# Handshake semaphores of the looped main phase in a row-wise cosine-similarity kernel, merged into one completion count per operand

A Trainium2 kernel in Tile, reviewed for correctness before it was run.

## The reference

~~~python
import numpy as np
def setup_inputs():
    return {
        "x": np.random.randn(8192, 8192).astype(np.float32),
        "y": np.random.randn(8192, 8192).astype(np.float32),
    }
def reference(x: np.ndarray, y: np.ndarray) -> np.ndarray:
    x_norm = np.linalg.norm(x, axis=1, keepdims=True)
    y_norm = np.linalg.norm(y, axis=1, keepdims=True)
    return np.sum(x * y, axis=1) / (x_norm.squeeze() * y_norm.squeeze() + 1e-8)
import numpy as _np_drawn
_drawn = setup_inputs
def setup_inputs():
    _np_drawn.random.seed(166764961)
    return _drawn()
~~~

## The kernel before

This version failed with a data race:

~~~text
RaceCondition: Single-core race (core 0)
READ(side_64) without proper synchronization with prior op WRITE(side_64) which is DVE instruction #1, but this READ is only synchronized with DVE instructions through #0.
Prior Instruction I-191 : DVE TensorCopy out=[dt.float32@side_64_set:[[4096, 128], [1, 4096]]] in=[dt.float32@slot0_61_set+12288:[[16384, 128], [1, 4096]]] 
Current Instruction I-195 : DVE TENSOR_TENSOR_REDUCE out=[dt.float32@side_64_set:[[4096, 128], [1, 4096]], dt.float32@gsum_67_set:R[DVE_tmp_548][[180, 128], [1, 1]]] in=[dt.float32@side_64_set:[[4096, 128], [1, 4096]], dt.float32@slot1_62_set+12288:[[16384, 128], [1, 4096]], 0, 1] isa_opcode=174 verify=True op_name=TENSOR_TENSOR_REDUCE rd1_en=True subdim=0 shape=CustomDveShape.TTSS imm2=0.0 row=1 perf_max=0 stateful=False 
~~~

~~~python
from contextlib import ExitStack
import concourse.bass as bass
import concourse.tile as tile
from concourse import bass_utils, mybir
from concourse._compat import with_exitstack
FP32 = mybir.dt.float32
U8 = mybir.dt.uint8
ALU = mybir.AluOpType
ACTF = mybir.ActivationFunctionType
AX = mybir.AxisListType
EPS = 1e-8
XX, YY, XY = 0, 1, 2
def first_load_and_last_wait(nc):
    blocks = nc.m.functions[0].blocks
    body = next(b for b in blocks if any(i.opcode == "DMACopy" for i in b.instructions))
    loads = [i for i in body.instructions if i.opcode == "DMACopy"][:2]
    assert not any(i.sync_info.on_wait for i in loads)
    opening = blocks[0]
    head = list(opening.instructions)
    at = 1 + next(n for n, i in enumerate(head)
                  if i.opcode == "ISA" and i.engine == loads[0].engine)
    body.instructions = [i for i in body.instructions if i.name not in {k.name for k in loads}]
    opening.instructions = head[:at] + loads + head[at:]
    closing = blocks[-1]
    for b in blocks:
        waits = [i for i in b.instructions
                 if i.sync_info and any(
                     "stored" in (w.ant_name or "") for w in i.sync_info.on_wait)]
        if waits:
            b.instructions = [i for i in b.instructions if i.name not in {w.name for w in waits}]
            closing.instructions = waits + list(closing.instructions)
class Queue:
    def __init__(self, engine, sem):
        self.engine, self.sem, self.count, self.seen = engine, sem, 0, {}
    def wait(self, *marks):
        need = {}
        for sem, n in marks:
            if self.seen.get(id(sem), 0) < n:
                need[id(sem)] = (sem, max(n, need.get(id(sem), (sem, 0))[1]))
        for key, (sem, n) in need.items():
            self.engine.wait_ge(sem, n)
            self.seen[key] = n
    def done(self, ins):
        ins.then_inc(self.sem, 1)
        self.count += 1
        return self.sem, self.count
@with_exitstack
def kernel_body(
    ctx: ExitStack,
    tc: tile.TileContext,
    x: bass.AP,
    y: bass.AP,
    out: bass.AP,
):
    nc = tc.nc
    nc.at_finalize(first_load_and_last_wait)
    P = nc.NUM_PARTITIONS
    n_rows, K = x.shape
    nt = n_rows // P
    NB, SLOTS = 4, 3
    G = (nt - NB) // 2
    R = G // SLOTS
    SIDE, BANK, VJUNK = 4096, 512, 3072
    CUT = 2 * K - SIDE
    HEAD = 16
    xg = x[0:G * 2 * P, :].rearrange("(r a p j) k -> r a p (j k)", a=SLOTS, p=P, j=2)
    yg = y[0:G * 2 * P, :].rearrange("(r a p j) k -> r a p (j k)", a=SLOTS, p=P, j=2)
    xv = x.rearrange("(t p) k -> t p k", p=P)
    yv = y.rearrange("(t p) k -> t p k", p=P)
    PIECES = [
        [("x", 8192, "A"), ("y", 8192, "A")],
        [("x", 8192, "A"), ("y", 8192, "A")],
        [("x", 8192, "A"), ("y", 4736, "A"), ("y", 3456, "A")],
        [("x", 3968, "A"), ("y", 3200, "A"), ("x", 2176, "A"), ("y", 640, "V"),
         ("y", 1024, "A"), ("y", 1280, "A"), ("x", 896, "A"), ("y", 896, "A"),
         ("x", 768, "A"), ("y", 384, "A"), ("y", 384, "A"), ("x", 384, "V"),
         ("y", 384, "A")],
    ]
    sb = ctx.enter_context(tc.tile_pool(name="sb", bufs=1))
    ps = ctx.enter_context(tc.tile_pool(name="ps", bufs=1, space=bass.MemoryType.PSUM))
    slots = [sb.tile([P, 2 * K], FP32, name=f"slot{s}") for s in range(SLOTS)]
    side = ps.tile([P, SIDE], FP32, name="side")
    junk = sb.tile([P, K], U8, name="junk")
    vjunk = sb.tile([P, VJUNK], U8, name="vjunk")
    gsum = sb.tile([P, 3, R, 2 * SLOTS], FP32, name="gsum")
    gnorm = sb.tile([P, 2, 2 * G], FP32, name="gnorm")
    gden = sb.tile([P, 2 * G], FP32, name="gden")
    gpart = sb.tile([P, R, SLOTS], FP32, name="gpart")
    bsum = sb.tile([P, 3, NB], FP32, name="bsum")
    bnorm = sb.tile([P, 2, NB], FP32, name="bnorm")
    bden = sb.tile([P, NB], FP32, name="bden")
    base = sb.tile([P, 3], FP32, name="base")
    fin = sb.tile([P, 1], FP32, name="fin")
    ident = sb.tile([P, P], FP32, name="ident")
    dummy = sb.tile([P, 1], FP32, name="dummy")
    orow = sb.tile([G, P, 2], FP32, name="orow")
    dots = sb.tile([NB, P], FP32, name="dots")
    orl = sb.tile([NB, P], FP32, name="orl")
    def sem(name):
        return tc.alloc_semaphore(name)
    first = sem("first")
    landed = [sem(f"landed{s}") for s in range(SLOTS)]
    for_act, for_dve = sem("for_act"), sem("for_dve")
    squared, x_squared, y_squared, dotted, used = (
        sem(n) for n in ("squared", "x_squared", "y_squared", "dotted", "used"))
    act, dve, pe, pool = (
        Queue(e, sem(n)) for e, n in (
            (nc.scalar, "act"), (nc.vector, "dve"), (nc.tensor, "pe"), (nc.gpsimd, "pool")))
    sp = Queue(nc.sync, None)
    def take(engine, s, n=1):
        engine.wait_ge(s, n).then_inc(s, -n)
    def square(src, acc, into=junk):
        return nc.scalar.activation(out=into, in_=src, func=ACTF.Square, accum_out=acc)
    def dot(a, b, acc, into, init=0.0):
        return nc.vector.tensor_tensor_reduce(
            out=into, in0=a, in1=b, scale=1.0, scalar=init, op0=ALU.mult, op1=ALU.add,
            accum_out=acc)
    def load(src, m):
        return nc.sync.dma_start(out=slots[m % SLOTS], in_=src).then_inc(landed[m % SLOTS], 16)
    again = [*landed, for_act, for_dve, squared, x_squared, y_squared, dotted]
    class Piece:
        def __init__(self, b, n):
            self.which, self.w, self.engine = PIECES[b][n]
            before = [q for q in PIECES[b][:n] if q[0] == self.which]
            self.i, a = len(before), sum(q[1] for q in before)
            half = slots[b % SLOTS]
            xs, ys = half[:, a:a + self.w], half[:, K + a:K + a + self.w]
            self.x, self.src = xs, xs if self.which == "x" else ys
            self.dram = (xv if self.which == "x" else yv)[nt - NB + b, :, a:a + self.w]
            self.mark = (again.pop() if again and b == NB - 1 else sem(f"piece{b}_{n}"), 16)
    pieces = [[Piece(b, n) for n in range(len(PIECES[b]))] for b in range(NB)]
    with tc.tile_critical():
        nc.sync.dma_start(out=slots[0][0:HEAD], in_=xg[0, 0, 0:HEAD]).then_inc(first, 16)
        nc.sync.dma_start(out=slots[0][HEAD:], in_=xg[0, 0, HEAD:]).then_inc(landed[0], 16)
        load(yg[0, 0], 1)
        load(xg[0, 1], 2)
        with nc.sync.Fori(0, R - 1) as r:
            for m in range(SLOTS, 3 * SLOTS):
                g, src = m // 2, (yg if m % 2 else xg)
                take(nc.sync, used)
                load(src[r + g // SLOTS, g % SLOTS], m)
        for m in range(2 * G - 3, 2 * G):
            sp.wait((used, m - 2 * G + SLOTS + 1))
            g, src = m // 2, (yg if m % 2 else xg)
            load(src[g // SLOTS, g % SLOTS], m)
        nc.tensor.wait_ge(first, 16)
        with nc.tensor.Fori(0, R):
            for m in range(2 * SLOTS):
                take(nc.tensor, landed[m % SLOTS], 16)
                if m % 2:
                    take(nc.tensor, x_squared)
                nc.tensor.sem_inc(for_act, 1)
                nc.tensor.sem_inc(for_dve, 1)
                if m % 2:
                    take(nc.tensor, dotted)
                    take(nc.tensor, y_squared)
                    nc.tensor.sem_inc(used, 1)
        nc.scalar.memzero(dummy).then_inc(squared, 1)
        take(nc.scalar, squared)
        nc.scalar.sqrt(out=dummy, in_=dummy).then_inc(squared, 1)
        take(nc.scalar, squared)
        with nc.scalar.Fori(0, R) as r:
            for m in range(2 * SLOTS):
                s, q, c = slots[m % SLOTS], (YY if m % 2 else XX), m // 2 * 2
                take(nc.scalar, for_act)
                square(s[:, 0:K], gsum[:, q, r, c:c + 1]).then_inc(squared, 1)
                take(nc.scalar, squared)
                square(s[:, K:], gsum[:, q, r, c + 1:c + 2]).then_inc(
                    y_squared if m % 2 else x_squared, 1)
        with nc.vector.Fori(0, R) as r:
            for a in range(SLOTS):
                xt, yt, c = slots[2 * a % SLOTS], slots[(2 * a + 1) % SLOTS], 2 * a
                take(nc.vector, for_dve)
                nc.vector.tensor_copy(out=side, in_=xt[:, CUT:])
                take(nc.vector, for_dve)
                dot(xt[:, K:CUT], yt[:, K:CUT], gpart[:, r, a:a + 1], xt[:, K:CUT])
                dot(xt[:, 0:K], yt[:, 0:K], gsum[:, XY, r, c:c + 1], xt[:, 0:K]).then_inc(
                    used, 1)
                dot(side, yt[:, CUT:], gsum[:, XY, r, c + 1:c + 2], side).then_inc(dotted, 1)
        pool.done(nc.gpsimd.memset(ident, 0.0))
        pool.wait((pool.sem, 1))
        identity = pool.done(nc.gpsimd.affine_select(
            out=ident, in_=ident, compare_op=ALU.not_equal, fill=1.0, base=0,
            pattern=[[-1, P]], channel_multiplier=1))
        class Ring:
            def __init__(self, tile_, queue):
                self.tile, self.queue, self.at, self.live = tile_, queue, 0, []
            def room(self, w):
                if self.at + w > self.tile.shape[-1]:
                    self.at = 0
                a, self.at = self.at, self.at + w
                old = [k for k in self.live if k[0] < a + w and k[1] > a]
                self.live = [k for k in self.live if k not in old] + [(a, a + w, None)]
                self.queue.wait(*[k[2] for k in old])
                return self.tile[:, a:a + w]
            def done(self, ins):
                a, b, _ = self.live.pop()
                mark = self.queue.done(ins)
                self.live.append((a, b, mark))
                return mark
        manys = {}
        for b in range(NB):
            ny = sum(1 for q in pieces[b] if q.which == "y")
            if ny > 1:
                m = max(len(pieces[b]) - ny, ny - 1 if b == NB - 1 else ny)
                parts = sb.tile([P, 3, m], FP32, name=f"parts{b}")
                manys[b] = parts, pool.done(nc.gpsimd.memset(parts, 0.0))
        ring = {"A": Ring(junk, act), "V": Ring(vjunk, dve)}
        def denominator(norm, den, *marks):
            pool.wait(*marks)
            m = pool.done(nc.gpsimd.tensor_mul(out=den, in0=norm[:, 0], in1=norm[:, 1]))
            pool.wait(m)
            return pool.done(nc.gpsimd.tensor_scalar_add(out=den, in0=den, scalar1=EPS))
        def reciprocal(den, mark):
            dve.wait(mark)
            return dve.done(nc.vector.reciprocal(out=den, in_=den))
        def flat(t):
            return t.rearrange("p q r c -> p q (r c)")
        def take_slot(b):
            if b < SLOTS:
                sp.wait((used, SLOTS + 1 + b))
            else:
                sp.wait(*freed[b - SLOTS])
        freed = {}
        act_late = []
        stores = []
        last = NB - 1
        for b in range(NB):
            parts, m_zero = bsum[:, :, b:b + 1], None
            if b in manys:
                parts, m_zero = manys[b]
            take_slot(b)
            for p in pieces[b]:
                nc.sync.dma_start(out=p.src, in_=p.dram).then_inc(p.mark[0], 16)
            marks = []
            xmarks = []
            for n, p in enumerate(pieces[b]):
                chained = b == last and n == len(pieces[b]) - 1
                if not chained:
                    acc = parts[:, XX if p.which == "x" else YY, p.i:p.i + 1]
                    xy, init = parts[:, XY, p.i:p.i + 1], 0.0
                else:
                    dve.wait(*marks)
                    m_base = dve.done(nc.vector.tensor_reduce(
                        out=base, in_=parts, axis=AX.X, op=ALU.add))
                    acc, xy, init = fin, bsum[:, XY, b:b + 1], base[:, XY:XY + 1]
                zero = [m_zero] if m_zero else []
                if p.engine == "A":
                    act.wait(p.mark, *zero)
                    mk = ring["A"].done(square(p.src, acc, ring["A"].room(p.w)))
                else:
                    dve.wait(p.mark, *zero)
                    mk = ring["V"].done(dot(p.src, p.src, acc, ring["V"].room(p.w)))
                marks.append(mk)
                if p.which == "x":
                    xmarks.append((p.mark, mk))
                else:
                    over = p.w > VJUNK
                    dve.wait(p.mark, *zero, *[q[0] for q in xmarks],
                             *([q[1] for q in xmarks] if over else []),
                             *([m_base] if chained else []))
                    if over:
                        mk_dot = dve.done(dot(p.x, p.src, xy, p.x, init))
                    else:
                        mk_dot = ring["V"].done(
                            dot(p.x, p.src, xy, ring["V"].room(p.w), init))
                    marks.append(mk_dot)
                if chained:
                    m_fin, m_dot = mk, marks[-1]
                if b == last and n == 4:
                    act.wait(m_sum)
                    m_norm = act.done(nc.scalar.activation(
                        out=bnorm[:, :, 0:last], in_=bsum[:, 0:2, 0:last], func=ACTF.Sqrt))
                    m_den = denominator(bnorm[:, :, 0:last], bden[:, 0:last], m_norm)
                if b == last and n == 6:
                    m_den = reciprocal(bden[:, 0:last], m_den)
            if b in manys and b != last:
                dve.wait(*marks)
                m_sum = dve.done(nc.vector.tensor_reduce(
                    out=bsum[:, :, b:b + 1], in_=parts, axis=AX.X, op=ALU.add))
            freed[b] = marks
            if b == 0:
                act.wait(*[k for k in marks if k[0] is act.sem])
                m_norm = act.done(nc.scalar.activation(
                    out=gnorm, in_=flat(gsum)[:, 0:2], func=ACTF.Sqrt))
                m_g = denominator(gnorm, gden, m_norm)
                odd = gsum[:, XY].rearrange("p r (a j) -> p r a j", j=2)[:, :, :, 1]
                pool.wait(marks[-1])
                m_odd = pool.done(nc.gpsimd.tensor_add(out=odd, in0=odd, in1=gpart))
            if b == 1:
                m_g = reciprocal(gden, m_g)
                pool.wait(m_g, m_odd)
                m_g = pool.done(nc.gpsimd.tensor_mul(
                    out=gden, in0=flat(gsum)[:, XY], in1=gden))
                rows = []
                for j in range(2):
                    t = side[0:G, j * BANK:j * BANK + P]
                    pe.wait(identity, m_g)
                    mk = pe.done(nc.tensor.transpose(
                        out=t, in_=gden[:, j:2 * G:2], identity=ident))
                    act_late.append((t, mk, orow[:, :, j]))
                stored = (sem("stored_groups"), 16)
            if b == 2:
                for t, mk, into in act_late:
                    act.wait(mk)
                    rows.append(act.done(nc.scalar.copy(out=into, in_=t)))
                act.wait(*rows)
                nc.scalar.dma_start(
                    out=out[0:G * 2 * P].rearrange("(g q) -> g q", q=2 * P),
                    in_=orow.rearrange("g p j -> g (p j)")).then_inc(stored[0], 16)
        psl = [side[0:NB, j * BANK:j * BANK + P] for j in range(2, 4)]
        act.wait(m_base)
        m_xn = act.done(nc.scalar.activation(
            out=bnorm[:, 0, last:], in_=base[:, XX:XX + 1], func=ACTF.Sqrt))
        act.wait(m_fin)
        m_yn = act.done(nc.scalar.activation(
            out=bnorm[:, 1, last:], in_=fin, func=ACTF.Sqrt, bias=base[:, YY:YY + 1]))
        pe.wait(identity, m_dot)
        m_xy = pe.done(nc.tensor.transpose(out=psl[0], in_=bsum[:, XY, :], identity=ident))
        act.wait(m_xy)
        m_dots = act.done(nc.scalar.copy(out=dots, in_=psl[0]))
        dve.wait(m_xn, m_yn)
        mk = dve.done(nc.vector.tensor_scalar(
            out=bden[:, last:], in0=bnorm[:, 1, last:], scalar1=bnorm[:, 0, last:],
            scalar2=EPS, op0=ALU.mult, op1=ALU.add))
        dve.wait(mk)
        mk = dve.done(nc.vector.reciprocal(out=bden[:, last:], in_=bden[:, last:]))
        pe.wait(m_den, mk)
        mk = pe.done(nc.tensor.transpose(out=psl[1], in_=bden, identity=ident))
        dve.wait(mk, m_dots)
        mk = dve.done(nc.vector.tensor_mul(out=orl, in0=psl[1], in1=dots))
        sp.wait(mk)
        stored_last = (sem("stored_last"), 16)
        nc.sync.dma_start(
            out=out.rearrange("(t p) -> t p", p=P)[nt - NB:, :], in_=orl).then_inc(
                stored_last[0], 16)
        sp.wait(stored, stored_last)
_INS = ['x', 'y']
_OUTS = [((8192,), 'float32')]
def kernel(**inputs):
    import numpy as _np
    import concourse.bacc as _bacc
    import concourse.tile as _tile
    from concourse import mybir as _mybir
    from concourse.bass_utils import run_bass_kernel_spmd as _run
    nc = _bacc.Bacc("TRN2", target_bir_lowering=False, num_devices=1)
    arrays, args = {}, []
    for name in _INS:
        a = _np.ascontiguousarray(inputs[name])
        if a.dtype.kind in "iu":
            a = a.astype(_np.int64)
        arrays[f"in_{name}_dram"] = a
        args.append(nc.dram_tensor(f"in_{name}_dram", a.shape, _mybir.dt.from_np(a.dtype), kind="ExternalInput").ap())
    for i, (shape, dtype) in enumerate(_OUTS):
        dt = _mybir.dt.from_np(_np.dtype(dtype))
        args.append(nc.dram_tensor(f"out_{i}_dram", shape, dt, kind="ExternalOutput").ap())
    with _tile.TileContext(nc) as tc:
        kernel_body(tc, *args)
    r = _run(nc, [arrays], core_ids=[0])
    got = tuple(r.results[0][f"out_{i}_dram"] for i in range(len(_OUTS)))
    return got[0]
~~~

## The change

The main phase streams pairs of x and y tiles through three slots, with TensorE's sequencer as the hub that releases ScalarE and VectorE. The change makes VectorE's copy of the x tail into PSUM report its completion. `x_done` counts both the ScalarE square of x and this copy, and `y_done` counts the ScalarE square of y and the last dot product. The hub takes two from each, so the dot that reads `side` starts only after the copy has landed, with one semaphore fewer than before.

~~~diff
--- before.py
+++ after.py
@@ -100,10 +100,10 @@
         return tc.alloc_semaphore(name)
     first = sem("first")
     landed = [sem(f"landed{s}") for s in range(SLOTS)]
     for_act, for_dve = sem("for_act"), sem("for_dve")
-    squared, x_squared, y_squared, dotted, used = (
-        sem(n) for n in ("squared", "x_squared", "y_squared", "dotted", "used"))
+    squared, x_done, y_done, used = (
+        sem(n) for n in ("squared", "x_done", "y_done", "used"))
     act, dve, pe, pool = (
         Queue(e, sem(n)) for e, n in (
             (nc.scalar, "act"), (nc.vector, "dve"), (nc.tensor, "pe"), (nc.gpsimd, "pool")))
     sp = Queue(nc.sync, None)
@@ -116,9 +116,9 @@
             out=into, in0=a, in1=b, scale=1.0, scalar=init, op0=ALU.mult, op1=ALU.add,
             accum_out=acc)
     def load(src, m):
         return nc.sync.dma_start(out=slots[m % SLOTS], in_=src).then_inc(landed[m % SLOTS], 16)
-    again = [*landed, for_act, for_dve, squared, x_squared, y_squared, dotted]
+    again = [*landed, for_act, for_dve, squared, x_done, y_done]
     class Piece:
         def __init__(self, b, n):
             self.which, self.w, self.engine = PIECES[b][n]
             before = [q for q in PIECES[b][:n] if q[0] == self.which]
@@ -147,14 +147,13 @@
         with nc.tensor.Fori(0, R):
             for m in range(2 * SLOTS):
                 take(nc.tensor, landed[m % SLOTS], 16)
                 if m % 2:
-                    take(nc.tensor, x_squared)
+                    take(nc.tensor, x_done, 2)
                 nc.tensor.sem_inc(for_act, 1)
                 nc.tensor.sem_inc(for_dve, 1)
                 if m % 2:
-                    take(nc.tensor, dotted)
-                    take(nc.tensor, y_squared)
+                    take(nc.tensor, y_done, 2)
                     nc.tensor.sem_inc(used, 1)
         nc.scalar.memzero(dummy).then_inc(squared, 1)
         take(nc.scalar, squared)
         nc.scalar.sqrt(out=dummy, in_=dummy).then_inc(squared, 1)
@@ -165,19 +164,19 @@
                 take(nc.scalar, for_act)
                 square(s[:, 0:K], gsum[:, q, r, c:c + 1]).then_inc(squared, 1)
                 take(nc.scalar, squared)
                 square(s[:, K:], gsum[:, q, r, c + 1:c + 2]).then_inc(
-                    y_squared if m % 2 else x_squared, 1)
+                    y_done if m % 2 else x_done, 1)
         with nc.vector.Fori(0, R) as r:
             for a in range(SLOTS):
                 xt, yt, c = slots[2 * a % SLOTS], slots[(2 * a + 1) % SLOTS], 2 * a
                 take(nc.vector, for_dve)
-                nc.vector.tensor_copy(out=side, in_=xt[:, CUT:])
+                nc.vector.tensor_copy(out=side, in_=xt[:, CUT:]).then_inc(x_done, 1)
                 take(nc.vector, for_dve)
                 dot(xt[:, K:CUT], yt[:, K:CUT], gpart[:, r, a:a + 1], xt[:, K:CUT])
                 dot(xt[:, 0:K], yt[:, 0:K], gsum[:, XY, r, c:c + 1], xt[:, 0:K]).then_inc(
                     used, 1)
-                dot(side, yt[:, CUT:], gsum[:, XY, r, c + 1:c + 2], side).then_inc(dotted, 1)
+                dot(side, yt[:, CUT:], gsum[:, XY, r, c + 1:c + 2], side).then_inc(y_done, 1)
         pool.done(nc.gpsimd.memset(ident, 0.0))
         pool.wait((pool.sem, 1))
         identity = pool.done(nc.gpsimd.affine_select(
             out=ident, in_=ident, compare_op=ALU.not_equal, fill=1.0, base=0,
~~~

## The check

The check is the build for the chip, then a run in the instruction-level simulator with its race detector on. The run must end, and the outputs must be finite and agree with the reference within bounds. The ways it can end:

A. it passes
B. a data race: two accesses to the same memory (SBUF, PSUM or DRAM) that nothing orders, a PSUM bank conflict among them
C. a semaphore race: a wait that different increments can meet, or an increment or clear that is not ordered with a wait and can change what the wait sees
D. deadlock or hang: instructions wait on each other for ever, whether the build finds the cycle, the simulator stops, or the run times out
E. NaN or inf turns up in an output or on the way
F. wrong values: finite, but they differ from the reference by more than the check allows
G. a read of memory that was never written or still holds another tile's data, or an access out of bounds
H. the build refuses the kernel: no space, an operand or instruction that the hardware rules do not allow, or a check of the builder such as low-precision accumulation
I. the chip stops the program with an error

## The review, before the run

**The reported race on `side`.** `tensor_copy(out=side, ...)` now carries `.then_inc(x_done, 1)`. TensorE runs `take(nc.tensor, x_done, 2)` before its second `sem_inc(for_dve, 1)`. VectorE takes that before the three dots, so `dot(side, ...)` is ordered behind the copy. The next pair's copy overwrites `side` only after D3 → `y_done` → `take(nc.tensor, y_done, 2)` → next `for_dve`. Both directions are closed.

**Counts per pair.**
- `x_done`: ScalarE +1 (second half of x), VectorE +1 (copy), TensorE −2.
- `y_done`: ScalarE +1, VectorE +1 (third dot), TensorE −2.
- Two unordered engines feed each semaphore, but the wait needs both increments. The next pair's increments need a later `for_act` or `for_dve`, so no other increment can meet the wait.
- `for_act` and `for_dve`: two up and two down per pair, each increment following the previous take.
- All return to zero after 30 pairs.

**`used`.** There are 60 increments: 30 from the second dot and 30 from TensorE. SP takes 9 × 6 = 54, leaving 6. The waits `m - 2 * G + SLOTS + 1` give 1, 2, 3 and `take_slot` gives 4, 5, 6. Increments come from two engines in a fixed order: x0's dot precedes the third dot, which precedes TensorE's y0. That in turn precedes the `for_dve` of pair 1. Load m needs increment m−2, and that is the one it waits for.

**Slots.** The in-place dots overwrite x after ScalarE has read it, because `x_done` reaching 2 includes the second square. The first square is covered by `take(nc.scalar, squared)`. A reload of x waits on the second dot's `used`, behind the first dot and the copy in queue order. A reload of y waits for `y_done` = 2.

**Deadlock.** The copy needs only x. The y load of pair n+1 needs only pair n's second dot. There is no cycle.

**Reused semaphores.** `again` now has 8 entries instead of 9, so `piece3_8` gets a fresh semaphore. The 13 pieces of the last block are still covered, and the semaphore total is unchanged. SP has seen `used` ≥ 6, which follows the last take of every reused semaphore.

**Tail.** These were checked and are ordered:
- `gsum` square sums, by `act.wait` on block 0's marks.
- `gsum` dot products and `gpart`, by `pool.wait(marks[-1])`.
- `parts`, by `m_zero` and by `dve.wait(*marks)` before each reduce.
- `freed[0]` before the slot 0 reload.
- PSUM transposes in banks 0–3, each behind `pe` marks. TensorE has already taken the last `y_done`.
- `junk` and `vjunk` inside the tail, by `Ring`.

**Numerics and space.** The dot splits into 0:K, K:CUT and CUT:2K, and `odd` adds `gpart`. The change adds no tile. SBUF is about 203 KiB plus small tiles, and the tool message shows the earlier version building and running.

**Least trusted place: `junk` at the loop exit.** The last looped square, y of pair 29, writes `junk[:, 0:8192]` and signals only TensorE through `y_done`. The first tail square also writes `junk[:, 0:8192]`, but `Ring.live` starts empty. It therefore waits only for `piece0_0`, whose DMA follows `used` ≥ 4, that is y28. No semaphore brings pair 29's last square back to ScalarE.

This is a same-engine write-after-write on scratch, harmless in value on an in-order queue. The code elsewhere guards such pairs (`take(nc.scalar, squared)`, `Ring.room`), so the detector may count them. The change leaves this place alone, and the earlier run stopped before reaching it. The finely cut tail suggests it has run in this form before, but no line of code proves it.

Chances: A 0.56, B 0.29, C 0.06, D 0.02, E 0.01, F 0.02, G 0.01, H 0.02, I 0.01.

Forecast: A

## The result

The version failed with a data race.

~~~text
RaceCondition: Single-core race (core 0)
WRITE(junk_65) without proper synchronization with prior op WRITE(junk_65) which is Activation instruction #122, but this WRITE is only synchronized with Activation instructions through #121.
Prior Instruction I-179 : ACT Activation out=[dt.uint8@junk_65_set:[[8192, 128], [1, 8192]], dt.float32@gsum_67_set:R[Activation_tmp_525][[180, 128], [1, 1]]] in=[dt.float32@slot2_63_set+8192:[[16384, 128], [1, 8192]], 0, 1, 0] func=ActivationFunctionType.Square  update:S[y_done]++1
Current Instruction I-220 : ACT Activation wait:S[piece0_0]>=16 out=[dt.uint8@junk_65_set:[[8192, 128], [1, 8192]], dt.float32@bsum_71_set:[[12, 128], [1, 1]]] in=[dt.float32@slot0_61_set:[[16384, 128], [1, 8192]], 0, 1, 0] func=ActivationFunctionType.Square  update:S[act]++1
~~~

## The repair

A later version passed the same check. Against the failing version:

~~~diff
--- before.py
+++ after.py
@@ -176,6 +176,7 @@
                 dot(xt[:, 0:K], yt[:, 0:K], gsum[:, XY, r, c:c + 1], xt[:, 0:K]).then_inc(
                     used, 1)
                 dot(side, yt[:, CUT:], gsum[:, XY, r, c + 1:c + 2], side).then_inc(y_done, 1)
+        act.wait((used, 2 * SLOTS))
         pool.done(nc.gpsimd.memset(ident, 0.0))
         pool.wait((pool.sem, 1))
         identity = pool.done(nc.gpsimd.affine_select(
~~~

## Why

The fault lies where ScalarE leaves its loop and starts the tail. Two squares write the same bytes of `junk`, and nothing tells ScalarE that the first has completed before it issues the second.

**Inside the loop the pairs are ordered.** The first square of a tile increments `squared`, and `take(nc.scalar, squared)` stands before the second. The second square signals TensorE through `x_done` or `y_done`. TensorE takes it before it raises `for_act` for the next tile, and ScalarE takes that. Each second square is thus ordered before the next tile's first square, but only through that round trip.

**At the exit there is no next `for_act`.** `R` is 10, so the loop holds 10 × 6 × 2 = 120 squares. With the `memzero` and the `sqrt` before it, Activation instruction #122 is the last square of the last trip. It is the second half of y of pair 29 (`m` = 5), which agrees with the message: it reads `slot2_63_set+8192` and updates `S[y_done]++1`. The preceding `take(nc.scalar, squared)` explains "only synchronized with Activation instructions through #121".

The first tail square, I-220, also writes `junk` columns 0 to 8191. `ring["A"]` starts with an empty `live` list, so `room` adds no wait. Block 0 has one y piece, so there is no `m_zero`. The only wait is `piece0_0`.

That DMA was released by `sp.wait((used, SLOTS + 1 + b))`, which is `used` ≥ 4 after SP has taken 54. It is met at increment 58. Pair n gives increments 2n+1 and 2n+2, so 58 belongs to y of pair 28. It says nothing about the last square of pair 29.

**The repair** adds `act.wait((used, 2 * SLOTS))` after the loops, which is `used` ≥ 6. ScalarE reaches it only after the last `for_act`. That needs x of pair 29 to have landed, and SP loads it after finishing all 54 takes. A value of 6 therefore means all 60 increments. The last comes from TensorE after `take(nc.tensor, y_done, 2)`, which needs square #122 to have completed.

This is a true ordering of the two writes and does not merely silence the check. The later version passed with this line as its only difference.

**The reviewed change did not create the fault.** Before it, the last square signalled `y_squared`, which only TensorE took. The `x_done` lines cure the earlier race on `side`, which did not recur. The earlier run stopped at I-195, the third dot of the first pair, so it could not show the loop exit.

Whether a private `squared` signal on the last square would also pass is not run.

## On a chip

Probably only the checker objects. `junk` is only ever an output of the squares and no line reads it, the two accumulator outputs go to different tiles (`gsum` and `bsum`), and the Trainium skill's page "PSUM — Partial Sum Buffer" calls ScalarE's queue strict FIFO. No run on a chip is shown.

## The review in hindsight

The review named the cause and chose another letter. It found the exact pair of writes, saw that `Ring.live` starts empty, worked out that `piece0_0` follows only y28, and stated that nothing brings the last square back to ScalarE. It then gave B 0.29 and forecast A.

The step that went wrong is the weight given to "harmless in value on an in-order queue", which is probably true but does not answer the check, together with "The finely cut tail suggests it has run in this form before". The check is not about values alone: a race detector runs too. That the form had run before was inferred from the look of the piece list, without proof, as the review itself said.

Two things already printed pointed to B. The earlier failure was itself between two instructions of one engine, DVE against DVE, so the detector does not accept queue order as synchronization, at least for a read after a write.

Also, the two squares of one tile read different halves and write different `gsum` columns. `junk` is the only memory they share, yet `take(nc.scalar, squared)` stands between them. The code pays for a wait on this same kind of pair inside the loop, and the exit lacks it. That wait is a strong hint and not a proof.

The rest of its tracing, of `side`, `used` and the merged counts, is consistent with the result.

## What to carry to other kernels

When a loop's instructions are ordered by a round trip through another engine, check the last trip separately: after the exit there is no next release, so look for what orders the first instruction behind the loop that touches the same memory. Count which trip an inherited wait really covers; here `used` ≥ 4 reached pair 28 and the hazard was in pair 29. This race detector reported two writes by one engine that no semaphore ordered, even to scratch that no line reads. After one race is repaired, the earlier run vouches for nothing past the point where it stopped.
